# A change to a kernel

A Trainium2 kernel in raw Bass. Each change is traced through the code before it is run; then its result is given, and at the end why.

## The inputs

From the reference program:

~~~python
D_MODEL = 1024
BATCH = 1
SEQ = 512
DEPTH = 2
GRID_W = 64
CTX_LEN = 256
HEAD_DIM = 64
MIX_HEADS = D_MODEL // HEAD_DIM
A_Q_HEADS = MIX_HEADS // 2
A_KV_HEADS = A_Q_HEADS // 4
B_Q_HEADS = MIX_HEADS - A_Q_HEADS
B_KV_HEADS = B_Q_HEADS // 4
WINDOW = 128
BLOCK = 128
NA_ROWS = 8
NA_COLS = 16
NA_QCOLS = 16
NA_KCOLS = NA_QCOLS + NA_COLS
C_HEADS = D_MODEL // (2 * HEAD_DIM)
C_V_DIM = 2 * HEAD_DIM
D_FF = 4 * D_MODEL
ROPE_THETA = 10000.0
EPS = 1e-6
A_QW = A_Q_HEADS * HEAD_DIM
A_KVW = A_KV_HEADS * HEAD_DIM
B_QW = B_Q_HEADS * HEAD_DIM
B_KVW = B_KV_HEADS * HEAD_DIM
EVEN_WIDTHS = (A_QW, A_KVW, A_KVW, B_QW, B_KVW, B_KVW)
EVEN_IN = A_QW + 2 * A_KVW + B_QW + 2 * B_KVW
EVEN_OUT = A_QW + B_QW
C_QKW = C_HEADS * 2 * HEAD_DIM
C_VW = C_HEADS * C_V_DIM
ODD_IN = 2 * C_QKW + C_VW
CONV_CH = D_MODEL // 4
CONV_WIDTH = 31
ATT_WIDTH = 3 * D_MODEL // 8
N_ATT_HEADS = ATT_WIDTH // HEAD_DIM
DILATION_PAIRS = ((128, 1), (512, 4), (2048, 16))
ATT_BLOCK = 128
N_MOD = 6
def setup_inputs(seed=0):
    out = dict(first_inputs(seed))
    for name, value in second_inputs(seed + 1).items():
        if name != "x":
            out[name + "_2"] = value
    return out
def setup_inputs(seed=0):
    import zlib
    import numpy as np
    out = dict(_drawn_inputs(seed))
    spreads = {}
    factors = {'norm1_g': 5.637,
     'a_sink': 8.0,
     'b_rpb': 8.0,
     'lam_q1': 8.0,
     'lam_k1': 3.196,
     'lam_q2': 3.333,
     'subln_g': 6.189,
     'norm1_w_2': 3.652,
     'conv_a_b_2': 8.0,
     'ln_a_w_2': 21.166,
     'ln_a_b_2': 52.612,
     'lb_gamma_2': 5.688,
     'rec_norm_w_2': 6.145,
     'norm2_w_2': 6.507}
    for name, (base, spread) in spreads.items():
        noise = np.random.default_rng([zlib.crc32(name.encode()), seed]).standard_normal(out[name].shape)
        drawn = base * np.exp(spread * noise) if base else spread * noise
        out[name] = jnp.asarray(drawn.astype(out[name].dtype))
    for name, factor in factors.items():
        out[name] = (out[name] * factor).astype(out[name].dtype)
    return out
~~~

## The kernel

This version passes the check below. Parts that the changes do not touch are left out, as marked.

~~~python
import math
from contextlib import ExitStack
import numpy as np
import concourse.bass as bass
from concourse import mybir
F32 = mybir.dt.float32
I32 = mybir.dt.int32
ALU = mybir.AluOpType
ACT = mybir.ActivationFunctionType
AX_X = mybir.AxisListType.X
P = 128
D = 1024
KT = D // P
S = 512
C = 256
T = S + C
# ... lines 17 to 24 left out
LAM_INIT = 0.8 - 0.6 * math.exp(-0.3)
# ... lines 26 to 39 left out
    def __init__(self, form, weight, chunks, by, role, index, source="h", cols=None, extra=None, squared=False):
        self.form, self.weight, self.by, self.role, self.index = form, weight, by, role, index
# ... lines 42 to 49 left out
    def __init__(self, role, weight, blocks, outs, k0, nk, source, cols, last=False, gate=G2, kinds=None):
        self.role, self.weight, self.blocks, self.outs = role, weight, blocks, outs
# ... lines 52 to 85 left out
        ps = []
# ... lines 87 to 110 left out
        ps = [Pass("ffn", f"up{layer}", (j, NB2 + j), (j, j), 0, 8, "h", S) for j in range(NB2)]
# ... lines 112 to 154 left out
def constants():
# ... lines 156 to 184 left out
    return dict(cos=cos, sin=sin, win=win, na=na.reshape(P, 3, 256), dist=rel * np.ones((P, 1)), logc=logc * np.ones((P, 1)),
                lev=lev, ident=np.eye(P))
SLOPES = [2.0 ** (-8.0 * i / 6) for i in range(1, 7)]
def build(nc, a, out):
    PHASES, CHUNKS = plan()
    with ExitStack() as ctx:
        def sb(name, shape, dt=F32):
            return ctx.enter_context(nc.sbuf_tensor(name, shape, dt))
        def sem(name):
            return ctx.enter_context(nc.semaphore(name))
        ps = ctx.enter_context(nc.psum_tensor("ps", [P, 8, 512], F32))
        psf = ps[:, :, :].rearrange("p b n -> p (b n)")
        ring = sb("ring", [P, RING, KT, P])
        X = sb("resid", [P, KT, T])
        H = sb("hbuf", [P, KT, T])
# ... lines 200 to 214 left out
        ident = sb("ident", [P, P])
# ... lines 216 to 224 left out
        small = sb("small", [P, 64])
        off = [0]
        def carve(n, pattern=None, **k):
            v = ARENA[:, off[0]:off[0] + n]
            off[0] += n
            assert off[0] <= ARENA_F, off[0]
            return v.rearrange(pattern, **k) if pattern else v
        off[0] = 0
        QT = carve(8 * T, "p (b t) -> p b t", b=8)
        KTT = carve(8 * T, "p (b t) -> p b t", b=8)
# ... lines 235 to 237 left out
        PT = carve(2 * T, "p (s t) -> p s t", s=2)
        YT = carve(2 * P, "p (s t) -> p s t", s=2)
# ... lines 240 to 246 left out
        SIN = carve(S)
        WIN = carve(2 * P, "p (v k) -> p v k", v=2)
        SINK = carve(8)
        SUBG = carve(1)
# ... lines 251 to 257 stand in the diff
        assert 8 * T + 2 * T + 6144 + 16 * P <= mark
        NA = ARENA[:, 17500:17500 + 3 * 256].rearrange("p (v k) -> p v k", v=3)
        RPBW = ARENA[:, 24990:24990 + 8 * 265].rearrange("p (h k) -> p h k", h=8)
        off[0] = 0
# ... lines 262 to 264 left out
        TH_AT = off[0]
# ... lines 266 to 268 left out
        TQ_AT = SQ_AT
        off[0] = TQ_AT + 16 * (S // 2)
        V = carve(2 * S, "p (g t) -> p g t", g=2)
        CFW = carve(3 * 2 * NB2, "p (b k) -> p b k", k=3)
# ... lines 273 to 277 left out
        def sums_of(p):
            if p.role == "in":
                return aring[:, :, :].rearrange("p s (k t) -> p s k t", k=p.h)
            if p.source == "h":
                at = TH_AT
            elif p.role == "down" and p.weight.startswith("mlp"):
                at = TH_AT if p.source == 3 else TQ_AT
            else:
                at = (TQ_AT, TH_AT, 0)[p.source]
            return ARENA[:, at:at + 4 * p.h * p.tw].rearrange("p (v k t) -> p v k t", v=4, k=p.h)
        def tokens_of(p):
            if p.source == "h":
                return H
            if p.weight.startswith("mlp"):
# ... lines 292 to 324 left out
        ET = carve(6)
# ... lines 326 to 333 left out
        def level_queries(v):
            k = v % 8
            return (X, H)[k // 4][:, 2 * (k % 4):2 * (k % 4) + 2, S:T]
# ... lines 337 to 391 left out
        scores_ready = sem("scores_ready")
        max_ready = sem("max_ready")
        probs_ready = sem("probs_ready")
        probs_mixed = sem("probs_mixed")
        inv_ready = sem("inv_ready")
        pt_ready = sem("pt_ready")
        pt_copied_act = sem("pt_copied_act")
        pt_copied_dve = sem("pt_copied_dve")
        o_ready = sem("o_ready")
        y_ready = sem("y_ready")
        yt_ready = sem("yt_ready")
        yt_taken = sem("yt_taken")
# ... lines 404 to 450 left out
        root_scale = sem("root_scale")
        lam_sums = sem("lam_sums")
        lam_exp = sem("lam_exp")
        gam_ready = sem("gam_ready")
# ... lines 455 to 460 stand in the diff
        log_ready = sem("log_ready")
        pool_step = sem("pool_step")
        block = ctx.enter_context(nc.Block())
        class Chain:
# ... lines 465 to 479 left out
        DIFF = differential_items()
        def key_tiles(pair):
            kind, _, n = pair
# ... lines 483 to 487 left out
        def sources(g):
            return H
        def product(pe, g):
            slot = psf[:, g.slot * 1024:(g.slot + 1) * 1024]
            if g.turn:
                pe.wait_ge(group_freed[g.slot], g.turn)
            src = sources(g)
            if g.form == "turn":
                pe.wait_ge(vbt_ready, 1)
                for t in range(8 * g.index, min(8 * g.index + 8, 10)):
                    mm = nc.tensor.transpose(slot[:, (t % 8) * P:(t % 8 + 1) * P], VBT[:, t * P:(t + 1) * P], ident[:, :])
                mm.then_inc(vb_turned, 1)
                return
            nkt = sum(n for _, _, n in g.chunks)
            if g.form == "feat":
                kt = k0 = g.chunks[0][1]
                for ci, (_, _, n) in enumerate(g.chunks):
# ... lines 505 to 556 left out
        for i in quick_phases:
# ... lines 558 to 587 left out
            for q in range(4 if PHASES[i]["layer"] < 2 else 3):
# ... lines 589 to 595 left out
                at = max([made] + before) + 2
# ... lines 597 to 640 left out
        def pair_scores(layer, pair, hx):
            kind, b, n = pair
            rows = slice(64 * hx, 64 * hx + 64)
            if kind == "e":
                return Q2[rows, b, n * P:(n + 1) * P], [(K2[rows, b, :], 0)]
            blk, kb = (b, 0) if kind in ("a", "ca") else (4 + b, 1)
            q, k = QT[rows, blk], KTT[rows, kb]
            if kind == "a":
                lo, hi = max(n - 1, 0), min(n + 1, 3)
                two = min(lo + 2, hi + 1)
                ks = [(k[:, S:T], 0), (k[:, lo * P:two * P], C)]
                if hi + 1 > two:
                    ks.append((k[:, hi * P:(hi + 1) * P], 512))
                return q[:, n * P:(n + 1) * P], ks
# ... lines 655 to 659 left out
        def pair_values(pair, hx):
            kind, b, n = pair
            own = slice(64 * hx, 64 * hx + 64)
            if kind == "e":
                return [V2[:, t, P * b + 64 * hx:P * b + 64 * hx + 64] for t in range(4)]
            if kind == "a":
                at = [4, 5] + list(range(max(n - 1, 0), min(n + 1, 3) + 1))
            elif kind == "b":
                at = [6 + 2 * n, 7 + 2 * n, 14, 15]
            else:
                at = [4, 5] if kind == "ca" else [14, 15]
            return [V0[:, t, own] for t in at]
        def out_rows(pair, hx):
            kind, b, _ = pair
            c = hx if kind == "e" else b % 2 if hx == 0 else 1 - b % 2
            return slice(64 * c, 64 * c + 64)
        def pair_target(pair, hx):
            kind, b, n = pair
            rows = slice(64 * (b % 2), 64 * (b % 2) + 64)
            blk = b // 2 + 2 * hx + (4 if kind in ("b", "cb") else 0)
            if kind == "a":
                return H[rows, blk, n * P:(n + 1) * P]
            if kind == "b":
                return H[rows, blk, 0:S].rearrange("p (r c) -> p r c", c=GRID)[:, :, 16 * n:16 * n + 16]
            return H[rows, blk, S + n * P:S + (n + 1) * P]
        def big(pair):
            return key_tiles(pair) > 4
        def pair_slot(p, pair, hx):
            bank = 2 * hx if big(pair) else 2 * (p % 2) + hx
            return psf[:, bank * 512:bank * 512 + key_tiles(pair) * P]
# ... lines 690 to 692 left out
        def turned_probs(layer, p):
            return (PT, PT_LATE)[p % 2] if layer == 0 else X[:, 4 * (p % 2):4 * (p % 2) + 4, S:T].rearrange("p (h a) t -> p h a t", h=2)
        def turned_tile(layer, p, hx, t):
            if layer == 0:
                return turned_probs(0, p)[:, hx, t * P:(t + 1) * P]
            return turned_probs(layer, p)[:, hx, t // 2, t % 2 * P:(t % 2 + 1) * P]
# ... lines 699 to 709 stand in the diff
        V1 = VV
# ... lines 711 to 719 stand in the diff
                sp.dma_start(dst, src).then_inc(s, 16)
            def first_mod(k):
                layer, nb, _ = mod_items[k]
                if k >= FIRST_MODS:
# ... lines 724 to 729 left out
            load(ident[:], a["ident"])
# ... lines 731 to 756 left out
            for kt in range(KT):
                sp.wait_ge(out_ready, kt + 1)
                sp.dma_start(out[kt], H[:, kt, 0:S]).then_inc(out_stored, 16)
            sp.wait_ge(out_stored, 16 * KT)
        @block.tensor
        def _(pe):
            def paired(layer):
                L, base = PAIRS[layer], pair_base[layer]
                N = len(L)
                def scores(p):
                    pair = L[p]
                    seen = p if big(pair) or (p and big(L[p - 1])) else p - 1
                    if base + seen > 0:
                        pe.wait_ge(pair_probs, 2 * (base + seen))
                    parts = len(pair_scores(layer, pair, 0)[1])
                    for part in range(parts):
                        for hx in range(2):
                            q, ks = pair_scores(layer, pair, hx)
                            k, at = ks[part]
                            n = 1
                            for d in k.shape[1:]:
                                n *= d
                            mm = nc.tensor.matmul(pair_slot(p, pair, hx)[:, at:at + n], q, k, start=True, stop=True)
                            if part == parts - 1:
                                mm.then_inc(pair_scored, 1)
                def turn(p):
                    pair = L[p]
                    for hx in range(2):
                        pe.wait_ge(pair_scaled, 2 * (base + p) + hx + 1)
                        if base + p:
                            pe.wait_ge(pair_copied, 2 * (base + p) + hx - 1)
                        for t in range(min(4, key_tiles(pair))):
                            mm = nc.tensor.transpose(ps[:, PAIR_PT[hx], t * P:(t + 1) * P], probs_of(layer, p, hx)[:, t * P:(t + 1) * P], ident[:, :])
                        mm.then_inc(pair_turned, 1)
                    if big(pair):
                        if tails(layer, p):
                            pe.wait_ge(tail_copied, tails(layer, p))
                        for hx in range(2):
                            mm = nc.tensor.transpose(ps[:, TAIL_BANK, hx * P:(hx + 1) * P], probs_of(layer, p, hx)[:, 512:640], ident[:, :])
                        mm.then_inc(tail_turned, 1)
                def values(p):
                    pair = L[p]
                    nt = key_tiles(pair)
                    pe.wait_ge(pair_copied, 2 * (base + p) + 2)
                    if big(pair):
                        pe.wait_ge(tail_copied, tails(layer, p) + 1)
                    if base + p:
                        pe.wait_ge(pair_out, base + p)
                    for t in range(nt):
                        for hx in range(2):
                            mm = nc.tensor.matmul(ps[out_rows(pair, hx), PAIR_O, 0:P], pair_values(pair, hx)[t], turned_tile(layer, p, hx, t),
                                                  start=t == 0, stop=t == nt - 1)
                    mm.then_inc(pair_summed, 1)
                if layer >= 2:
                    conv_mean(layer - 2)
                for p in range(N + 3):
# ... lines 813 to 818 left out
                    if p < N:
                        scores(p)
                    if 2 <= p < N + 2:
                        turn(p - 2)
                    if p >= 3:
                        values(p - 3)
                    if layer >= 2 and p == 2:
# ... lines 826 to 838 stand in the diff
                        pe.wait_ge(pt_copied_act, j)
                        pe.wait_ge(pt_copied_dve, j)
                    for t in range(6):
                        src = PB[:, 2 * (j % 2), t * P:(t + 1) * P]
                        mm = nc.tensor.transpose(ps[:, PT_BANK[t // 4], (t % 4) * P:(t % 4 + 1) * P], src, ident[:, :])
                    mm.then_inc(pt_ready, 1)
                def values(j):
                    vt = diff_values(DIFF[2 * j])
# ... lines 847 to 872 stand in the diff
                nt = cols // P
                if g.turn:
                    pe.wait_ge(group_freed[g.slot], g.turn)
                if i == first0:
                    for j in range(KT - 1):
                        pe.wait_ge(sq_ready, j + 1)
                        for t in range(nt):
                            nc.tensor.matmul(slot[:, t:t + 1], H[:, j, t * P:(t + 1) * P], ones[:, 0:1], start=j == 0 and t == 0,
# ... lines 881 to 896 left out
                for j in range(KT - 1 if i == first0 else KT - 2, KT):
                    pe.wait_ge(sq_ready, KT * n + j + 1)
                    last = H[:, j, :] if i == first0 else SQ[:, j % 2, :]
# ... lines 900 to 904 left out
                for t in range(nt):
                    mm = nc.tensor.transpose(slot[:, t * P:(t + 1) * P], roots[:, 1, t:t + 1].broadcast_to([P, P]), ident[:, :])
                if i == double:
                    for t in range(nt):
                        mm = nc.tensor.transpose(slot[:, 512 + t * P:512 + (t + 1) * P], roots[:, 3, t:t + 1].broadcast_to([P, P]), ident[:, :])
                mm.then_inc(rstd_spread, 1)
            def together(groups):
                for kt in range(KT):
                    pe.wait_ge(h_ready, kt + 1)
                    for g in groups:
# ... lines 915 to 917 left out
                        for lo, hi in ((0, S), (S, T)):
                            mm = nc.tensor.matmul(psf[:, g.slot * 1024 + lo:g.slot * 1024 + hi], ring[:, c % RING, kt, :], H[:, kt, lo:hi],
# ... lines 920 to 932 left out
            def scan(i):
                n = scan_phases.index(i)
                for b in range(3):
                    blk = 3 * n + b
                    for d in range(2):
# ... lines 938 to 941 left out
                        for hx in range(2):
                            rows = slice(64 * hx, 64 * hx + 64)
                            for j in range(d, 4):
# ... lines 945 to 947 left out
                                for t in (range(j, 4) if d == 0 else range(j)):
                                    lhs, rhs = KF[rows, d, j * P:(j + 1) * P], QF[rows, d, t * P:(t + 1) * P]
                                    if t == j:
                                        lhs, rhs = KS[rows, j * P:(j + 1) * P], QR[rows, b, t * P:(t + 1) * P]
# ... lines 952 to 1124 left out
        def _(act):
            chain = Chain(act, act_chain)
            def take(g):
                slot = psf[:, g.slot * 1024:(g.slot + 1) * 1024]
                if g.form == "turn":
# ... lines 1130 to 1134 left out
                if role == "rope_q":
                    nc.scalar.activation(QT[:, j, 0:g.cols], slot[:, 0:g.cols], ACT.Copy, scale=0.125).then_inc(freed, 1)
                    act.drain().then_inc(rope_in, 1)
                elif role == "rope_k":
                    nc.scalar.activation(KTT[:, j, 0:T], slot[:, 0:T], ACT.Copy).then_inc(freed, 1)
                    act.drain().then_inc(rope_in, 1)
                elif role == "va":
                    nc.scalar.activation(V0[:, 0:6, :], slot[:, 0:768].rearrange("p (t v) -> p t v", t=6), ACT.Copy).then_inc(freed, 1)
                elif role == "vbt":
                    grid = slot[:, 0:S].rearrange("p (r c) -> p r c", c=GRID)
                    for m, c0 in enumerate((0, 8, 24, 32)):
                        nc.scalar.activation(VBT[:, m * 256:(m + 1) * 256].rearrange("p (r c) -> p r c", c=32), grid[:, :, c0:c0 + 32], ACT.Copy)
                    nc.scalar.activation(VBT[:, 1024:1280], slot[:, S:T], ACT.Copy).then_inc(freed, 1)
                    act.drain().then_inc(vbt_ready, 1)
                elif role == "vb":
                    n = 8 if j == 0 else 2
                    nc.scalar.activation(V0[:, 6 + 8 * j:6 + 8 * j + n, :], slot[:, 0:n * P].rearrange("p (t v) -> p t v", t=n), ACT.Copy).then_inc(freed, 1)
            def paired(layer):
                L, base = PAIRS[layer], pair_base[layer]
                N = len(L)
                def probs(p, hx):
# ... lines 1156 to 1162 left out
                    if pair[0] in ("a", "ca"):
                        h = pair[1] + 4 * hx
                        nc.scalar.activation(small[:, 8 + i % 4:9 + i % 4], SINK[:, h:h + 1], ACT.Exp, bias=small[:, i % 4:i % 4 + 1])
                    nc.scalar.activation(probs_of(layer, p, hx)[:, 0:key_tiles(pair) * P], pair_slot(p, pair, hx), ACT.Exp,
                                         bias=small[:, i % 4:i % 4 + 1], accum_out=small[:, 4 + i % 4:5 + i % 4]).then_inc(pair_probs, 1)
                def copy(p, hx):
# ... lines 1169 to 1177 left out
                    nc.scalar.activation(dst, src, ACT.Copy).then_inc(pair_copied, 1)
                def take(p):
                    pair = L[p]
                    act.wait_ge(pair_summed, base + p + 1)
                    nc.scalar.activation(H[:, 2 + pair[1], pair[2] * P:(pair[2] + 1) * P], ps[:, PAIR_O, 0:P], ACT.Copy).then_inc(pair_out, 1)
# ... lines 1183 to 1197 left out
            def differential():
                nv = len(DIFF) // 2
                def probs(i):
                    act.wait_ge(max_ready, i + 1)
                    if i >= 4:
                        act.wait_ge(pt_ready, i // 2 - 1)
                    nc.scalar.activation(PB[:, i % 4, 0:T], s_slot(i)[:, 0:T], ACT.Exp, bias=small[:, i % 4:i % 4 + 1],
                                         accum_out=small[:, 4 + i % 4:5 + i % 4]).then_inc(probs_ready, 1)
                def copy_pt(j):
                    act.wait_ge(pt_ready, j + 1)
# ... lines 1208 to 1234 stand in the diff
                    act.wait_ge(sq_summed, (KT - 3) * (n - 1) + j - 2)
                nc.scalar.activation(dst[:, 0:cols], X[:, blk, 0:cols], ACT.Square).then_inc(sq_ready, 1)
                if norm_phases[n] == double:
                    dst = ACCG if j == 0 else SQG[:, j % 2, :]
                    if j >= 3:
                        act.wait_ge(sqg_summed, j - 2)
                    nc.scalar.activation(dst, X[:, blk, 0:S], ACT.Square, scale=fin_g[:, 0, blk:blk + 1]).then_inc(sqg_ready, 1)
            def quick(i, ph):
                L, cols, layer = ph["passes"], ph["cols"], ph["layer"]
                N, tw = len(L), cols // 2
                def keep_p1(n):
# ... lines 1246 to 1248 left out
                    nc.scalar.activation(P1B[:, 0:tw], ps[:, XB[n % 2], 0:tw], ACT.Copy).then_inc(quick_act, 1)
                def take_c21(m):
                    p = L[m]
                    act.wait_ge(quick_done, PROD[i, "P4", m])
                    if p.role == "in":
                        src = ps[:, XB[m % 2], 0:tw]
                        nc.scalar.activation(quick_home(p, 1, 0, tw), turned_view(p, src), ACT.Copy).then_inc(quick_act, 1)
# ... lines 1256 to 1262 left out
                    nc.scalar.activation(dst, ps[:, XB[m % 2], 0:tw], ACT.Copy).then_inc(quick_act, 1)
                def keep_u2(n):
# ... lines 1265 to 1267 left out
                    nc.scalar.activation(second_sum(i, n)[:, 0:tw], ps[:, XB[n % 2], 0:tw], ACT.Copy).then_inc(quick_act, 1)
                def keep_u3(n):
# ... lines 1270 to 1272 left out
                    nc.scalar.activation(third_sum(i)[:, 0:tw], ps[:, XB[n % 2], 0:tw], ACT.Copy).then_inc(quick_act, 1)
                def functions(m, half):
# ... lines 1275 to 1282 left out
                    elif kind == "z":
                        nc.scalar.activation(KR[:, j, :], t, ACT.Sigmoid, scale=-1.0)
# ... lines 1285 to 1291 left out
                def centers(m):
# ... lines 1293 to 1297 left out
                    for g in range(2):
                        nc.scalar.activation(V[:, g, :], U[:, g, m % 2, 1:1 + S], ACT.Copy,
                                             scale=CFW[:, g * NB2 + j, 1:2]).then_inc(conv_first, 1)
# ... lines 1301 to 1345 left out
            def norm(i, ph):
# ... lines 1347 to 1352 left out
                nc.scalar.activation(roots[:, 0, 0:nt], slot[:, 0:nt], ACT.Sqrt, bias=small[:, 40:41]).then_inc(stats_root, 1)
                if i == double:
                    act.wait_ge(mean_ready, 1)
                    nc.scalar.activation(roots[:, 2, 0:nt], roots[:, 2, 0:nt], ACT.Sqrt, bias=small[:, 40:41]).then_inc(mean_root, 1)
# ... lines 1357 to 1370 left out
            def conv_root(n):
                act.wait_ge(ln_mean, 2 * n + 2)
                nc.scalar.activation(R[:, 0:S], ps[:, TAIL_BANK, :], ACT.Sqrt, bias=small[:, 40:41]).then_inc(ln_root, 1)
# ... lines 1374 to 1377 left out
            def fetch_mod(k):
                layer, nb, _ = mod_items[k]
# ... lines 1380 to 1387 left out
            def scan(i):
# ... lines 1389 to 1402 left out
                def end_queries(u):
# ... lines 1404 to 1408 left out
                    for x in range(3):
                        t = (2, 3, 3)[x] if d == 0 else (0, 1, 0)[x]
                        y = nc.scalar.activation(QX[:, 3 * d + x, :], QF[:, d, t * P:(t + 1) * P], ACT.Copy,
                                                 scale=ET[:, 3 * d + x:3 * d + x + 1])
# ... lines 1413 to 1419 left out
                def take_pairs(u):
                    blk, d = 3 * n + u // 2, u % 2
                    for hx in range(2):
                        hh = 2 * blk + hx
                        for j in range(d, 4):
# ... lines 1425 to 1429 left out
                            nc.scalar.activation(AM[:, hx, j, lo:hi], ps[:, r % 2, lo:hi], ACT.Copy).then_inc(pair_taken, 1)
# ... lines 1431 to 1445 left out
                def squares(blk):
                    for hx in range(2):
# ... lines 1448 to 1451 left out
                        for t in range(4):
                            x = nc.scalar.activation(SQR[:, hx, 64 * t:64 * t + 64], own_values(hx)[:, t], ACT.Square, scale=0.125,
                                                     accum_out=small[:, 24 + 4 * hx + t:25 + 4 * hx + t])
                        x.then_inc(sor_ready, 1)
                def outputs(blk):
                    for hx in range(2):
# ... lines 1458 to 1461 left out
                        for t in range(4):
                            x = nc.scalar.activation(SO[:, t, 64 * hx:64 * hx + 64], own_values(hx)[:, t], ACT.Copy,
                                                     scale=small[:, 36 + 16 * hx + t:37 + 16 * hx + t])
                        x.then_inc(so_taken, 1)
                def keep_early(share):
                    layer = PHASES[i]["layer"]
                    for m in share:
# ... lines 1469 to 1473 left out
                        nc.scalar.activation(PART[m % 2], ps[:, EARLY_BANK[m], :], ACT.Copy,
                                             scale=mod[:, layer, g.extra + m, 0:1]).then_inc(early_taken, 1)
                nc.scalar.activation(roots[:, 0, KT - 1:KT], small[:, 40:41], ACT.Exp)
# ... lines 1477 to 1499 left out
            for j in range(KT):
                act.wait_ge(x_in[j], 16)
                nc.scalar.activation(H[:, j, 0:T], X[:, j, 0:T], ACT.Square).then_inc(sq_ready, 1)
# ... lines 1503 to 1534 left out
        def _(dve):
            chain = Chain(dve, dve_chain)
            def take(g):
                slot = psf[:, g.slot * 1024:(g.slot + 1) * 1024]
                freed = group_freed[g.slot]
                role, j = g.role, g.index
                if role in ("rope_q", "rope_k"):
                    n = rope_groups.index(g)
                    buf = (QT if role == "rope_q" else KTT)[:, j, 0:S]
                    dve.wait_ge(rope_in, n + 1)
                    nc.vector.stream_shuffle(ROTB[:, n % 2, 0:S], buf, ROT).then_inc(rot_ready, 1)
                    dve.wait_ge(rot_ready, n + 1)
# ... lines 1547 to 1558 stand in the diff
                    for m in range(4):
                        nc.vector.tensor_scalar(QT[:, j, m * P:(m + 1) * P].rearrange("p (r c) -> p r c", c=16),
                                                slot[:, 0:S].rearrange("p (r c) -> p r c", c=GRID)[:, :, 16 * m:16 * m + 16],
                                                0.125, None, ALU.mult)
                    nc.vector.tensor_scalar(QT[:, j, S:T], slot[:, S:T], 0.125, None, ALU.mult).then_inc(freed, 1)
                elif role == "plain_k":
                    nc.vector.tensor_copy(KTT[:, j, 0:T], slot[:, 0:T]).then_inc(freed, 1)
                elif role == "v1":
                    nc.vector.tensor_copy(V1[:, :, j * P:(j + 1) * P], slot[:, 0:768].rearrange("p (t v) -> p t v", t=6)).then_inc(freed, 1)
                elif role == "residual":
                    rs = ranges(g.cols)
                    layer = int(g.weight[-1])
# ... lines 1571 to 1576 left out
            def paired(layer):
                L, base = PAIRS[layer], pair_base[layer]
                N = len(L)
                def maxima(p, hx):
                    pair = L[p]
                    kind, b, n = pair
                    i = 2 * p + hx
                    dve.wait_ge(pair_scored, 2 * base + i + 1)
                    s = pair_slot(p, pair, hx)
                    if kind == "a":
                        masks = []
                        if n > 0:
                            masks.append((C, 0))
                        if n < 3:
                            masks.append((C + P if n == 0 else 512, 1))
                        for at, m in masks:
                            x = nc.vector.tensor_tensor(s[:, at:at + P], s[:, at:at + P], WIN[:, m, :], ALU.add)
                        chain(x)
                    if kind == "b":
                        v = (0, 1, 1, 2)[n]
                        dve.wait_ge(bias_built, 8 * v + 8)
                        chain(nc.vector.tensor_tensor(s[:, 0:256], s[:, 0:256], BM[:, b + 4 * hx, v, :], ALU.add))
                    if kind == "e":
                        if b:
                            dve.wait_ge(bias2_built, 4 * (layer - 2) + 2 * b)
                        at = 384 - P * n
                        chain(nc.vector.scalar_tensor_tensor(out=s, in0=s, scalar=0.125, in1=BIAS[:, 2 * b + hx, at:at + 512],
                                                             op0=ALU.mult, op1=ALU.add))
                    nm = small[:, i % 4:i % 4 + 1]
                    if kind in ("a", "ca"):
                        h = b + 4 * hx
                        chain(nc.vector.tensor_reduce(small[:, 48 + i % 8:49 + i % 8], s, AX_X, ALU.max))
                        nc.vector.tensor_scalar(nm, small[:, 48 + i % 8:49 + i % 8], SINK[:, h:h + 1], -1.0, ALU.max, ALU.mult).then_inc(pair_maxed, 1)
                    else:
                        nc.vector.tensor_reduce(nm, s, AX_X, ALU.max, negate=True).then_inc(pair_maxed, 1)
                def inverse(p, hx):
                    i = 2 * p + hx
                    dve.wait_ge(pair_probs, 2 * base + i + 1)
                    l = small[:, 4 + i % 4:5 + i % 4]
                    if L[p][0] in ("a", "ca"):
                        chain(nc.vector.tensor_tensor(l, l, small[:, 8 + i % 4:9 + i % 4], ALU.add))
                    nc.vector.reciprocal(small[:, 12 + i % 4:13 + i % 4], l).then_inc(pair_inverse, 1)
# ... lines 1619 to 1637 left out
                for p in range(N + 3):
                    if p < N:
                        maxima(p, 0)
                        maxima(p, 1)
# ... lines 1642 to 1654 left out
            def differential():
                nv = len(DIFF) // 2
                def maxima(i):
                    dve.wait_ge(scores_ready, i + 1)
                    nc.vector.tensor_reduce(small[:, i % 4:i % 4 + 1], s_slot(i)[:, 0:T], AX_X, ALU.max, negate=True).then_inc(max_ready, 1)
                def inverse(i):
                    dve.wait_ge(probs_ready, i + 1)
                    l = small[:, 4 + i % 4:5 + i % 4]
                    inv = small[:, 12 + i % 4:13 + i % 4]
                    if i % 2:
                        chain(nc.vector.reciprocal(inv, l))
                        i0 = i - 1
                        nc.vector.scalar_tensor_tensor(out=inv, in0=inv, scalar=LAMS[:, 7:8], in1=small[:, 4 + i0 % 4:5 + i0 % 4],
# ... lines 1668 to 1670 left out
                def mix(j):
                    dve.wait_ge(inv_ready, 2 * j + 2)
                    i1 = 2 * j + 1
                    nc.vector.scalar_tensor_tensor(out=PB[:, 2 * (j % 2), 0:T], in0=PB[:, 2 * (j % 2) + 1, 0:T],
# ... lines 1675 to 1681 stand in the diff
                    if j >= 2:
                        dve.wait_ge(o_ready, j - 1)
# ... lines 1684 to 1704 stand in the diff
                    r = 3 * (u % 2) + u // 2
                    x = nc.vector.tensor_tensor_scan(E[:, r, t, 1:129], ONE1, LF[:, r, t * P:(t + 1) * P], 0.0, ALU.mult, ALU.add)
                    if t == 3:
                        x.then_inc(cumulated, 1)
# ... lines 1709 to 1724 left out
            def first_scaling(slot, inverse):
# ... lines 1726 to 1728 left out
                for kt in range(KT):
# ... lines 1730 to 1739 left out
                    for lo, hi, s_ in ranges(T):
                        x = nc.vector.scalar_tensor_tensor(out=H[:, kt, lo:hi], in0=X[:, kt, lo:hi], scalar=gs[:, 0, 0, kt, s_:s_ + 1],
                                                           in1=slot[:, lo:hi], op0=ALU.mult, op1=ALU.mult)
                    x.then_inc(scaled_ready, 1)
            def norm(i, ph):
                n = norm_phases.index(i)
                g = ph["groups"][0]
                slot = psf[:, g.slot * 1024:(g.slot + 1) * 1024]
# ... lines 1748 to 1774 left out
                for kt in range(KT if i != first0 else 0):
                    for lo, hi, s_ in ranges(cols):
                        scale = fin_g[:, 1, kt:kt + 1] if final else gs[:, layer, which, kt, s_:s_ + 1]
                        x = nc.vector.scalar_tensor_tensor(out=H[:, kt, lo:hi], in0=X[:, kt, lo:hi], scalar=scale,
# ... lines 1779 to 1940 left out
            def lam1():
                for m in range(2):
                    chain(nc.vector.tensor_tensor(LAMV[:, 2 * m, :], LAMV[:, 2 * m, :], LAMV[:, 2 * m + 1, :], ALU.mult))
                    chain(nc.vector.reduce_sum(LAMS[:, m:m + 1], LAMV[:, 2 * m, :], AX_X))
                dve.drain().then_inc(lam_sums, 1)
                dve.wait_ge(lam_exp, 1)
                chain(nc.vector.tensor_tensor(LAMS[:, 4:5], LAMS[:, 3:4], LAMS[:, 2:3], ALU.subtract))
                chain(nc.vector.tensor_scalar(LAMS[:, 7:8], LAMS[:, 4:5], -LAM_INIT, None, ALU.add))
            def bounds(k):
                g0, g1 = GAM[:, 0].rearrange("p l b -> p (l b)"), GAM[:, 1].rearrange("p l b -> p (l b)")
                chain(nc.vector.tensor_tensor(GTMP[:, 0], g0, g1, ALU.max))
                chain(nc.vector.tensor_tensor(GTMP[:, 1], g0, GTMP[:, 0], ALU.subtract))
                chain(nc.vector.tensor_tensor(GTMP[:, 2], g1, GTMP[:, 0], ALU.subtract))
                dve.drain().then_inc(gam_ready, 1)
                dve.wait_ge(gam_exp, k + 1)
# ... lines 1956 to 2099 left out
        def _(pool):
            def load(dst, src, s):
                nc.gpsimd.dma_start(dst, src).then_inc(s, 16)
            steps = [0]
            def inverse_root(dst, src):
                steps[0] += 1
                nc.gpsimd.tensor_scalar(src, src, EPS, None, ALU.add).then_inc(pool_step, 1)
                pool.wait_ge(pool_step, steps[0])
                return nc.gpsimd.tensor_tensor(dst, src, small[:, 44:44 + dst.shape[1]], ALU.pow)
# ... lines 2109 to 2179 left out
            def bias2(n, h):
# ... lines 2181 to 2184 left out
                nc.gpsimd.tensor_scalar(BIAS[:, h, :], DIST, -SLOPES[h], 1.0, ALU.mult, ALU.mult).then_inc(pool_step, 1)
                steps[0] += 1
                pool.wait_ge(pool_step, steps[0])
                nc.gpsimd.tensor_tensor(BIAS[:, h, :], BIAS[:, h, :], LOGC, ALU.add).then_inc(bias2_built, 1)
            def paired(layer):
# ... lines 2190 to 2192 left out
                for p, pair in enumerate(L):
                    for hx in range(2):
# ... lines 2195 to 2197 left out
                        nc.gpsimd.tensor_scalar(v, v, small[:, 12 + i % 4:13 + i % 4], 1.0, ALU.mult, ALU.mult).then_inc(pair_scaled, 1)
# ... lines 2199 to 2203 left out
            def layer_loads(i):
# ... lines 2205 to 2215 left out
                if i == first1:
# ... lines 2217 to 2219 left out
                    load(SUBG, a["subg"], layer_in)
# ... lines 2221 to 2233 left out
            nc.gpsimd.memset(small[:, 44:48], -0.5).then_inc(pool_step, 1)
            steps[0] = 1
            pool.wait_ge(pool_step, 1)
            for i, ph in enumerate(PHASES):
# ... lines 2238 to 2251 left out
                            add_square(next_norm(i), g.index, g.cols)
                elif kind == "quick":
                    quick(i, ph)
                elif kind == "attention" and layer == 1:
# ... lines 2256 to 2265 stand in the diff
                    n = scan_phases.index(i)
                    def queries(u):
                        b, d = u // 2, u % 2
                        pool.wait_ge(level_decay, 6 * n + u + 1)
                        for li, m in enumerate(LEVELS):
# ... lines 2271 to 2276 left out
                            for hx in range(2):
                                rows = slice(64 * hx, 64 * hx + 64)
                                for half in range(2):
                                    x = nc.gpsimd.tensor_tensor(dst[rows, half, hx], w[rows, 2 * half:2 * half + 2],
                                                                q[rows, 2 * half:2 * half + 2], ALU.mult)
                            x.then_inc(query_ready, 1)
                    def roots(blk, level):
                        pool.wait_ge(query_ready, level)
                        for hx in range(2):
# ... lines 2286 to 2289 left out
                            inverse_root(small[:, 36 + 16 * hx:40 + 16 * hx], small[:, 24 + 4 * hx:28 + 4 * hx]).then_inc(so_inv, 1)
# ... lines 2291 to 2306 left out
                    for half in (X, H):
                        spare = half[:, :, S:T].rearrange("p k (c h v) -> p k h c v", c=2, h=2)
                        nc.gpsimd.memset(spare[0:64, :, 1], 0.0)
                        nc.gpsimd.memset(spare[64:P, :, 0], 0.0).then_inc(pool_step, 1)
                        steps[0] += 1
                        pool.wait_ge(pool_step, steps[0])
# ... lines 2313 to 2322 left out
def tiles(w):
    k, n = w.shape
    return np.ascontiguousarray(w.reshape(k // P, P, n // P, P).transpose(2, 1, 0, 3))
def rows(w):
    return np.ascontiguousarray(w.T).reshape(-1, P, w.shape[0])
# ... lines 2328 to 2358 left out
    arrays["odd_in"] = tiles(x["odd_w_in"][0])
# ... lines 2360 to 2379 left out
~~~

## The check

Each version is built for the chip and then run in the instruction-level simulator with its race detector on. The run must end, and the outputs must be finite and agree with the reference within bounds. A version can fail by a data race, a semaphore race, a deadlock, NaN or inf, wrong values, a read of memory that it has not written, or a refusal by the build. The simulator fills memory that was never written with NaN and refuses most reads of bytes that still belong to an earlier tile. The race detector takes semaphore waits and drains, with what follows from them, as order. Queue order serves between TensorE's matmuls and transposes, except in the row-tile case below; on another engine it does not order a compute instruction's write after an earlier compute instruction's read, whatever the distance. It also counts as data races, when nothing orders them, two engines on one PSUM bank and 32-partition quadrant, reads included; two matmuls from different row tiles of one tiling mode into one bank and quadrant; and two Pool instructions in which different Q7 cores both read or both write the same 16 partitions, the cores being counted from each operand's start partition. A wait on an engine's compute instruction covers its earlier compute instructions. Most reads of SBUF or PSUM bytes last written under another tensor's name are refused, padding included.

## Change 1, to the kernel above

~~~diff
--- before.py
+++ after.py
@@ -251,7 +251,7 @@
         LAMV = carve(4 * DH, "p (v k) -> p v k", v=4)
         LAMS = carve(8)
         SUBT = carve(P)
-        QB1 = carve(8 * 2 * P, "p (b t) -> p b t", b=8)
+        OC = carve(2 * P, "p (s t) -> p s t", s=2)
         after_att = off[0]
         PT_LATE = ARENA[:, 15872:15872 + 2 * T].rearrange("p (b t) -> p b t", b=2)
         V0 = ARENA[:, 8 * T + 2 * T + 6144:8 * T + 2 * T + 6144 + 16 * P].rearrange("p (t v) -> p t v", t=16)
@@ -455,6 +455,7 @@
         gam_exp = sem("gam_exp")
         o_squares = sem("o_squares")
         o_inv = sem("o_inv")
+        o_copied = sem("o_copied")
         so_inv = sem("so_inv")
         gate_clamped = sem("gate_clamped")
         z_ready = sem("z_ready")
@@ -699,11 +700,8 @@
         PAIR_PT, TAIL_BANK, PAIR_O = (4, 7), 5, 6
         def diff_scores(item):
             h, n, m = item
-            k = KTT[:, h]
-            if m == 0:
-                q = QT[:, h, n * P:(n + 1) * P]
-            else:
-                q = (QT[:, h, S:T], QB1[:, h, :])[n // 2][:, n % 2 * P:(n % 2 + 1) * P]
+            rows = slice(64 * m, 64 * m + 64)
+            k, q = KTT[rows, h], QT[rows, h, n * P:(n + 1) * P]
             return q, [(k[:, 0:512], 0), (k[:, 512:T], 512)]
         def diff_values(item):
             return [V1[:, t, item[0] * P:(item[0] + 1) * P] for t in range(6)]
@@ -711,9 +709,9 @@
         def pair_index(blk, d, hx, j):
             return 14 * blk + 8 * d + (4 - d) * hx + j - d
         def s_slot(i):
-            return psf[:, (i % 2) * 1024:(i % 2) * 1024 + 1024]
-        PT_BANK = (4, 5)
-        O_BANK, Y_BANK = 6, 7
+            return psf[:, (i % 3) * 1024:(i % 3) * 1024 + 1024]
+        PT_BANK = (6, 7)
+        DIFF_O, DIFF_Y = ps[:, 7, 2 * P:3 * P], ps[:, 7, 3 * P:4 * P]
         @block.sync
         def _(sp):
             def load(dst, src, s=consts_in):
@@ -826,13 +824,16 @@
                         conv_variance(layer - 2)
             def differential():
                 nv = len(DIFF) // 2
-                def scores(i):
-                    q, ks = diff_scores(DIFF[i])
-                    if i >= 2:
-                        pe.wait_ge(probs_ready, i - 1)
-                    for k, off_ in ks:
-                        mm = nc.tensor.matmul(s_slot(i)[:, off_:off_ + k.shape[1]], q, k, start=True, stop=True)
-                    mm.then_inc(scores_ready, 1)
+                def scores(j):
+                    if j:
+                        pe.wait_ge(probs_ready, 2 * j - 1)
+                    for part in range(2):
+                        for i in (2 * j, 2 * j + 1):
+                            q, ks = diff_scores(DIFF[i])
+                            k, at = ks[part]
+                            mm = nc.tensor.matmul(s_slot(i)[:, at:at + k.shape[1]], q, k, start=True, stop=True)
+                            if part:
+                                mm.then_inc(scores_ready, 1)
                 def turn(j):
                     pe.wait_ge(probs_mixed, j + 1)
                     if j >= 1:
@@ -847,26 +848,27 @@
                     pe.wait_ge(pt_copied_act, j + 1)
                     pe.wait_ge(pt_copied_dve, j + 1)
                     if j >= 1:
-                        pe.wait_ge(y_ready, j)
+                        pe.wait_ge(o_copied, j)
+                    if j >= 3:
+                        pe.wait_ge(yt_taken, j - 2)
                     for t in range(6):
-                        mm = nc.tensor.matmul(ps[:, O_BANK, (j % 2) * P:(j % 2 + 1) * P], PT[:, j % 2, t * P:(t + 1) * P],
-                                              vt[t], start=t == 0, stop=t == 5)
+                        mm = nc.tensor.matmul(DIFF_O, PT[:, j % 2, t * P:(t + 1) * P], vt[t], start=t == 0, stop=t == 5)
                     mm.then_inc(o_ready, 1)
                 def turn_y(y):
                     pe.wait_ge(y_ready, y + 1)
                     if y >= 1:
                         pe.wait_ge(yt_taken, y)
-                    nc.tensor.transpose(ps[:, Y_BANK, (y % 2) * P:(y % 2 + 1) * P], YT[:, y % 2, :], ident[:, :]).then_inc(yt_ready, 1)
-                for j in range(nv + 4):
+                    pe.wait_ge(o_copied, min(y + 2, nv))
+                    nc.tensor.transpose(DIFF_Y, YT[:, y % 2, :], ident[:, :]).then_inc(yt_ready, 1)
+                for j in range(nv + 5):
                     if j < nv:
-                        scores(2 * j)
-                        scores(2 * j + 1)
+                        scores(j)
+                    if 3 <= j <= nv + 2:
+                        values(j - 3)
+                    if 5 <= j:
+                        turn_y(j - 5)
                     if 2 <= j <= nv + 1:
-                        values(j - 2)
-                    if 4 <= j:
-                        turn_y(j - 4)
-                    if 1 <= j <= nv:
-                        turn(j - 1)
+                        turn(j - 2)
             def norm(i, g, cols):
                 n = norm_phases.index(i)
                 slot = psf[:, g.slot * 1024:(g.slot + 1) * 1024]
@@ -1208,27 +1210,32 @@
                     if j >= 2:
                         act.wait_ge(o_ready, j - 1)
                     nc.scalar.activation(PT[:, j % 2, 0:512], ps[:, PT_BANK[0], 0:512], ACT.Copy).then_inc(pt_copied_act, 1)
-                def square_o(j):
+                def copy_o(j):
                     act.wait_ge(o_ready, j + 1)
-                    act.wait_ge(root_scale, j + 1)
-                    nc.scalar.activation(SUBT, ps[:, O_BANK, (j % 2) * P:(j % 2 + 1) * P], ACT.Square, scale=small[:, 28 + j % 4:29 + j % 4],
-                                         accum_out=small[:, 20 + j % 2:21 + j % 2]).then_inc(o_squares, 1)
-                def scale_o(j):
+                    act.wait_ge(pt_ready, min(j + 2, nv))
                     if j >= 2:
                         act.wait_ge(yt_ready, j - 1)
-                    act.wait_ge(o_inv, j + 1)
-                    nc.scalar.activation(YT[:, j % 2, :], ps[:, O_BANK, (j % 2) * P:(j % 2 + 1) * P], ACT.Copy,
-                                         scale=small[:, 24 + j % 2:25 + j % 2]).then_inc(y_ready, 1)
+                    if j >= 2:
+                        act.wait_ge(y_ready, j - 1)
+                    nc.scalar.activation(OC[:, j % 2, :], DIFF_O, ACT.Copy).then_inc(o_copied, 1)
+                def square_o(j):
+                    act.wait_ge(o_copied, j + 1)
+                    act.wait_ge(root_scale, j + 1)
+                    if j >= 2:
+                        act.wait_ge(o_inv, j - 1)
+                    nc.scalar.activation(SUBT, OC[:, j % 2, :], ACT.Square, scale=small[:, 48 + j % 8:49 + j % 8],
+                                         accum_out=small[:, 20 + j % 2:21 + j % 2]).then_inc(o_squares, 1)
                 for j in range(nv + 3):
-                    if j >= 3:
-                        scale_o(j - 3)
                     if j < nv:
                         probs(2 * j)
+                    if 2 <= j <= nv + 1:
+                        copy_pt(j - 2)
+                    if j >= 3:
+                        copy_o(j - 3)
+                    if j < nv:
                         probs(2 * j + 1)
-                    if 2 <= j <= nv + 1:
-                        square_o(j - 2)
-                    if 1 <= j <= nv:
-                        copy_pt(j - 1)
+                    if j >= 3:
+                        square_o(j - 3)
             def square(n, j, blk, cols):
                 dst = ACC if j == 0 else SQ[:, j % 2, :]
                 if j >= 3:
@@ -1547,12 +1554,6 @@
                     chain(nc.vector.tensor_tensor(buf, buf, COS, ALU.mult))
                     dve.wait_ge(rot_scaled, n + 1)
                     chain(nc.vector.tensor_tensor(buf, buf, ROTB[:, n % 2, 0:S], ALU.add))
-                    if g.weight == "odd_in" and role == "rope_q":
-                        nc.vector.tensor_copy(QT[64:P, j, S:T], QT[64:P, j, 0:2 * P])
-                        chain(nc.vector.tensor_copy(QB1[64:P, j, :], QT[64:P, j, 2 * P:S]))
-                        nc.vector.memset(QT[64:P, j, 0:S], 0.0)
-                        nc.vector.memset(QT[0:64, j, S:T], 0.0)
-                        nc.vector.memset(QB1[0:64, j, :], 0.0)
                     return
                 dve.wait_ge(chunk_done, g.done)
                 if role == "plain_q":
@@ -1675,7 +1676,7 @@
                                                    scalar=small[:, 12 + i1 % 4:13 + i1 % 4], in1=PB[:, 2 * (j % 2), 0:T],
                                                    op0=ALU.mult, op1=ALU.add).then_inc(probs_mixed, 1)
                     i0 = 2 * j
-                    nc.vector.tensor_scalar(small[:, 28 + j % 4:29 + j % 4], small[:, 12 + i0 % 4:13 + i0 % 4], P ** -0.5, None,
+                    nc.vector.tensor_scalar(small[:, 48 + j % 8:49 + j % 8], small[:, 12 + i0 % 4:13 + i0 % 4], P ** -0.5, None,
                                             ALU.mult).then_inc(root_scale, 1)
                 def copy_pt(j):
                     dve.wait_ge(pt_ready, j + 1)
@@ -1684,21 +1685,23 @@
                     nc.vector.tensor_copy(PT[:, j % 2, 512:T], ps[:, PT_BANK[1], 0:2 * P]).then_inc(pt_copied_dve, 1)
                 def take_y(y):
                     dve.wait_ge(yt_ready, y + 1)
+                    dve.wait_ge(pt_ready, min(y + 4, nv))
+                    dve.wait_ge(o_ready, min(y + 3, nv))
                     h, n, _ = DIFF[2 * y]
-                    nc.vector.tensor_scalar(H[:, h, n * P:(n + 1) * P], ps[:, Y_BANK, (y % 2) * P:(y % 2 + 1) * P], SUBG, 1.0 - LAM_INIT,
+                    nc.vector.tensor_scalar(H[:, h, n * P:(n + 1) * P], DIFF_Y, SUBG, (1.0 - LAM_INIT) * P ** 0.5,
                                             ALU.mult, ALU.mult).then_inc(yt_taken, 1)
-                for j in range(nv + 4):
+                for j in range(nv + 5):
+                    if j < nv:
+                        maxima(2 * j)
+                        maxima(2 * j + 1)
+                    if 2 <= j <= nv + 1:
+                        copy_pt(j - 2)
+                    if j >= 5:
+                        take_y(j - 5)
                     if 1 <= j <= nv:
                         inverse(2 * j - 2)
                         inverse(2 * j - 1)
                         mix(j - 1)
-                    if j < nv:
-                        maxima(2 * j)
-                        maxima(2 * j + 1)
-                    if 1 <= j <= nv:
-                        copy_pt(j - 1)
-                    if j >= 4:
-                        take_y(j - 4)
             def cumulate(share):
                 for k in share:
                     u, t = k // 4, k % 4
@@ -2256,10 +2259,12 @@
                     for j in range(len(DIFF) // 2):
                         pool.wait_ge(o_squares, j + 1)
                         v = small[:, 24 + j % 2:25 + j % 2]
-                        inverse_root(v, small[:, 20 + j % 2:21 + j % 2]).then_inc(pool_step, 1)
-                        steps[0] += 1
-                        pool.wait_ge(pool_step, steps[0])
-                        nc.gpsimd.tensor_scalar(v, v, small[:, 28 + j % 4:29 + j % 4], P ** 0.5, ALU.mult, ALU.mult).then_inc(o_inv, 1)
+                        inverse_root(v, small[:, 20 + j % 2:21 + j % 2]).then_inc(o_inv, 1)
+                        pool.wait_ge(o_inv, j + 1)
+                        if j >= 2:
+                            pool.wait_ge(yt_ready, j - 1)
+                        nc.gpsimd.tensor_scalar(YT[:, j % 2, :], OC[:, j % 2, :], v, small[:, 48 + j % 8:49 + j % 8],
+                                                ALU.mult, ALU.mult).then_inc(y_ready, 1)
                 elif kind == "attention":
                     paired(layer)
                 elif kind == "scan":
~~~

### Trace

1. Hunks in order.
- Carve: `QB1` (2048 floats) becomes `OC` (256 floats).
- New semaphore `o_copied`.
- `diff_scores`: `q` and `k` become 64-partition slices `rows = slice(64 * m, 64 * m + 64)`.
- `s_slot`: three slots, banks 0-1, 2-3, 4-5; `PT_BANK` = (6, 7); `DIFF_O` and `DIFF_Y` are columns 256:384 and 384:512 of bank 7.
- PE `scores(j)`: both items of a pair interleaved, wait `probs_ready >= 2j-1`.
- PE `values`, `turn_y` and loop: waits on `o_copied`, `yt_taken`; lags 3, 5, 2.
- ACT: new `copy_o` into `OC`, `square_o` reads `OC`, `scale_o` removed, loop reordered.
- DVE rope: zero-padding block removed.
- DVE `mix`: scale column moves to `small[:, 48 + j % 8]`.
- DVE `take_y` and loop: reads `DIFF_Y`, new waits, factor `P ** 0.5`, reordered.
- Pool: writes `YT` from `OC`, increments `y_ready` and `o_inv`.

2. Loop bodies at trip J. PE: scores(J), values(J-3), turn_y(J-5), turn(J-2). ACT: probs(2J), copy_pt(J-2), copy_o(J-3), probs(2J+1), square_o(J-3). DVE: maxima(2J), maxima(2J+1), copy_pt(J-2), take_y(J-5), inverse(2J-2), inverse(2J-1), mix(J-1). The body of `differential_items` is left out; `m` is 0 or 1 by `diff_scores`.

3. Score slots. Item i reuses the slot of item i-3. scores(2) writes items 4, 5 into slots 1, 2, last read by probs(1), probs(2), and waits `probs_ready >= 3`, met by probs(2). scores(1) writes items 2, 3 into slots 2, 0 and waits for probs(0). probs(i) follows maxima(i) through `max_ready`, so the DVE reads are covered as well. Row tiles: m=0 and m=1 of one pair go to different slots; an earlier item in the same slot from the other row tile is ordered by `scores_ready`, `max_ready`, `probs_ready`. `scores_ready` increments on part 1, item 2j first, giving i+1 after item i. The Trainium skill, page "TensorE: Matmul & The Clock Gate", states that matmuls start and end in program order, so the part-0 write is done too. Slots are safe.

4. Values of the scores. Before, `q` was zero-padded to 128 rows so only half m contributed; the 64-row slices give the same sum. Both operands start at partition 0 or 64. The removed block held one `chain` wait, whose count `Chain` keeps itself; the preceding `chain(... ALU.add)` on `buf` remains. `QB1` has no printed user left.

5. Bank 7, TensorE writers against readers. The Trainium skill, page "PSUM — Partial Sum Buffer", says two engines on one bank and quadrant collide, reads included, whatever the columns. Accessors: PE turn, values, turn_y; DVE copy_pt, take_y; ACT copy_o.
- values(j) writes at trip j+3. It follows copy_o(j-1) by `o_copied >= j`. copy_o(j) waits `o_ready >= j+1`. take_y(j-3) is covered by `yt_taken >= j-2`; take_y(j-2) waits `o_ready >= j+1`. DVE copy_pt(j) is covered by `pt_copied_dve >= j+1`; copy_pt(j+1) waits turn(j+1), later in PE order.
- turn_y(y) at trip y+5 waits `yt_taken >= y`, that is take_y(y-1) at DVE trip y+4, which follows copy_pt(y+2) on DVE. It waits `o_copied >= y+2`, copy_o(y+1); copy_o(y+2) waits `yt_ready >= y+1`. copy_pt(y+3) waits turn(y+3), after turn_y(y).
- turn(j) at trip j+2 waits `pt_copied_dve >= j`. copy_o(j-2) was covered by values(j-1) earlier in the trip, take_y(j-4) by turn_y(j-3). copy_o(j-1) waits `pt_ready >= j+1`, take_y(j-3) waits `pt_ready >= j+1`; both come after turn(j). The TensorE pairs close.
- The six matmuls of values are consecutive on PE, so no other `start` clears the bank inside the group.

6. Bank 7, ACT against DVE. Is `nc.scalar.activation(OC[:, j % 2, :], DIFF_O, ACT.Copy)` ordered against `nc.vector.tensor_copy(PT[:, j % 2, 512:T], ps[:, PT_BANK[1], 0:2 * P])`? Take copy_o(0) at ACT trip 3. It waits `o_ready >= 1` and `pt_ready >= 2`, which turn(1) raises at the end of PE trip 3. DVE copy_pt(1), at DVE trip 3, waits `pt_ready >= 2`, the same increment; `o_ready` is waited on only for j >= 2. Both read bank 7 on all four quadrants.
- What ACT knows before copy_o(0): probs(6) waited `max_ready >= 7`, maxima(6), which stands before copy_pt(1) on DVE. turn(1) waited `pt_copied_dve >= 1`, copy_pt(0) only, and `probs_mixed >= 2`, mix(1) of DVE trip 2. values(0) waited copy_pt(0). Nothing covers copy_pt(1).
- What DVE knows before copy_pt(1): `scores_ready >= 8` from scores(3), which waited `probs_ready >= 5`, probs(4) of ACT trip 2; inverse(3) waited probs(3). `o_copied` first reaches PE in values(1), trip 4, after turn(1). Nothing covers copy_o(0).
- The gap repeats: copy_o(j) against copy_pt(j+1) on every trip with j+1 < nv. Likewise copy_o(2) and take_y(0) both wait `pt_ready >= 4`, `o_ready >= 3`, `yt_ready >= 1`, and neither waits on the other. Two engines read one bank and quadrant without order: a bank conflict.

7. Is there a deadlock before trip 3 ends? PE trip 3: scores(3) needs probs(4), done in ACT trip 2 first. values(0) needs ACT copy_pt(0) (trip 2, after turn(0) of PE trip 2, which needs mix(0) of DVE trip 1) and DVE copy_pt(0) (trip 2, after maxima(5), scores(2)). turn(1) needs mix(1), DVE trip 2, needing probs(3) of ACT trip 1. All are reachable. Middle trip 5: turn_y(0) needs `y_ready >= 1` (Pool 0, after square_o(0), ACT trip 3) and copy_o(1) (ACT trip 4, after turn(2), PE trip 4). copy_o(2) needs `yt_ready >= 1`, `y_ready >= 1`, turn(3), all in PE trip 5 or before; probs(11) behind it is first needed by inverse(11) in DVE trip 6. Last: turn_y(nv-1) waits `o_copied >= nv`, reached at ACT trip nv+2. No cycle.

8. SBUF reuse. `OC[:, j % 2]` is rewritten after `y_ready >= j-1`, Pool's read of j-2, which follows square_o(j-2) through `o_squares`. `YT[:, j % 2]` is rewritten after `yt_ready >= j-1`. `small[:, 20 + j % 2]` is rewritten after `o_inv >= j-1`. Pool reads `small[:, 48 + j % 8]` after square_o(j), which waited `root_scale`; its rewrite at mix(j+8) follows take_y(j+4) on DVE. `small[:, i % 4]`: maxima(i) follows scores, which waited probs(i-3) or probs(i-2), so probs(i-4) is done. `small[:, 12:16]` stays on DVE. The `PB` wait `pt_ready >= i // 2 - 1` is turn(i//2-2), after mix of that pair. `PT` rewrites wait `o_ready >= j-1`. Columns 48:56 are also used by the paired `maxima` on DVE; the phase waits are left out.

9. Legality and arithmetic. Pool now reads `OC`, in SBUF, with two fp32 pointer scalars, all from partition 0. This carve of the arena shrinks by 1792 floats. Before, YT = O · root · scale · sqrt(P); now sqrt(P) is applied in `take_y`, the same product.

10. Weighing. Build, values and liveness hold on the printed lines. The one fault is step 6: the ACT read of `DIFF_O` in copy_o(0) and the DVE read of `ps[:, 7, 0:256]` in copy_pt(1) are released by the same `pt_ready` count with no wait between them, on every schedule. The forecast is a data race on PSUM bank 7 at trip 3 of the differential attention.

Verdict before the run: it fails with a data race (chance of passing: 4 in 100).

### Result

The version failed with a data race.

~~~text
PsumBankConflict: PSUM bank conflict (core 0): Activation READ(ps) and the earlier DVE READ(ps) both use PSUM bank 7, partitions 0-31, and nothing orders them: the earlier instruction is DVE instruction #1298 and engine Activation is only synchronized with DVE instructions through #1296.
Prior Instruction I-21336 : DVE TensorCopy wait:S[pt_ready]>=2 out=[dt.float32@arena_set+22784:[[27784, 128], [1, 256]]] in=[dt.float32@ps_set+3584:[[4096, 128], [1, 256]]]  update:S[pt_copied_dve]++1
Current Instruction I-15187 : ACT Activation wait:S[pt_ready]>=2 out=[dt.float32@arena_set+24977:[[27784, 128], [1, 128]]] in=[dt.float32@ps_set+3840:[[4096, 128], [1, 128]], 0, 1, 0] func=ActivationFunctionType.Copy  update:S[o_copied]++1
~~~

## Trying a fix

Step 6 already found this. The Activation instruction is `copy_o(0)`, at column 3840 of `ps`; DVE #1298 is `copy_pt(1)`, at 3584. Both wait `pt_ready` >= 2. The repair is to order `copy_o(j)` after `copy_pt(j+1)`, and `take_y(j-2)` after `copy_o(j)`, step 6's second pair.

~~~diff
--- before.py
+++ after.py
@@ -1213,5 +1213,5 @@
                 def copy_o(j):
                     act.wait_ge(o_ready, j + 1)
-                    act.wait_ge(pt_ready, min(j + 2, nv))
+                    act.wait_ge(pt_copied_dve, min(j + 2, nv))
                     if j >= 2:
                         act.wait_ge(yt_ready, j - 1)
@@ -1687,5 +1687,5 @@
                     dve.wait_ge(yt_ready, y + 1)
                     dve.wait_ge(pt_ready, min(y + 4, nv))
-                    dve.wait_ge(o_ready, min(y + 3, nv))
+                    dve.wait_ge(o_copied, min(y + 3, nv))
                     h, n, _ = DIFF[2 * y]
                     nc.vector.tensor_scalar(H[:, h, n * P:(n + 1) * P], DIFF_Y, SUBG, (1.0 - LAM_INIT) * P ** 0.5,
~~~

The new counts imply the old ones, so every TensorE order stays. On DVE `copy_pt(j+1)` precedes `take_y(j-2)`, and it needs only `probs(2j+4)` of the previous ACT trip, so the order `copy_pt`, `copy_o`, `take_y` closes no cycle. The `min` caps match the nv increments. Pairs further apart are ordered through `values` and `turn_y`. The risk left is a second fault in left-out phase boundaries or in the reuse of `small` or the arena. Chance of passing: 82 in 100.

The patched version passed the check.

The run confirms, in the simulator and not on a chip, that the two waits cure the fault and close no cycle. The second wait was not tested alone. The overlap of `copy_o` with VectorE's bank-7 reads goes, which the rule requires. The forecast's "needs only `probs(2j+4)`" is false: `copy_pt(j+1)` also needs `copy_o(j-1)`, through `values(j)` and `turn(j+1)`, but that too stands in the previous ACT trip.

## Why change 1 failed

The rule is in the message and in the Trainium skill, page "PSUM — Partial Sum Buffer": two engines on one bank and quadrant collide, reads against reads and disjoint columns included, with an error status and wrong data. On a chip the two reads would collide whenever they overlap in time. Before the change the output lay in bank 6, read only by ScalarE, and VectorE's `copy_pt` read bank 5.

The trace in hindsight. Step 6 decided it, and the message names its first pair. Its second, `copy_o(2)` against `take_y(0)`, was not reached by the first run; the patched version orders both pairs. Step 2 (`differential_items`), step 4 (the count kept by `Chain`) and step 8 (phase waits around `small` columns 48:56) rested on left-out lines. The patched version keeps the 64-row slices, the three score slots, those columns and `take_y` on VectorE, so its pass bears out steps 3, 4 and 8 for the simulator only. Step 7 was not run beyond the first conflict in the failing version; the patched version ran to the end with two waits changed.

To carry over. When a change packs several PSUM regions into one bank, list every engine that touches each 32-partition quadrant of that bank and check ScalarE against VectorE as well as TensorE against each reader. A semaphore count that releases two readers on different engines does not order them with each other; in one quadrant they need another order between them, even on disjoint columns.
